# A change to a kernel

A Trainium2 kernel in raw Bass. Each change is traced through the code before it is run; then its result is given, and at the end why.

## The inputs

From the reference program:

~~~python
D_MODEL = 1024
BATCH = 1
SEQ = 256
DEPTH = 2
DEC_BATCH = 8
DEC_SEQ = 4
PAST_LEN = 2048
PAGE_SIZE = 128
N_MIXERS = 2
N_MLSTM_LAYERS = (DEPTH + 1) // 2
N_NSA_LAYERS = DEPTH // 2
NORM_EPS = 1e-6
M_HEADS = 8
M_DK = D_MODEL // 16
M_DV = D_MODEL // M_HEADS
M_CHUNK = 64
M_PROJ = 2 * M_HEADS * M_DK + 2 * M_HEADS * M_DV + 2 * M_HEADS
A_HEADS = 16
A_KV = 4
A_REP = A_HEADS // A_KV
A_DH = D_MODEL // A_HEADS
ROT_DIM = A_DH // 4
ROPE_THETA = 500000.0
CMP_STRIDE = 16
CMP_LEN = 2 * CMP_STRIDE
CMP_HID = A_DH
SEL_BLK = 64
N_SEL = 16
WINDOW = 512
SEL_QBLK = 64
WIN_QBLK = 128
A_QW = A_HEADS * A_DH
A_KVW = 3 * 2 * A_KV * A_DH
A_PROJ = A_QW + A_KVW + 3 * A_HEADS
ATTN_SCALE = A_DH ** -0.5
P_HEADS = 8
P_NKEYS = 128
P_EXPERTS = P_NKEYS * P_NKEYS
P_QDIM = 256
P_TOPK = 16
P_TOK_BLK = 256
kernel_name = 'hybrid_mlstm_nsa_peer_step'
~~~

The reference program's inputs, by name, type and shape:

~~~text
x_prompt: float32 [1, 256, 1024]
x_sample: float32 [8, 4, 1024]
cache_cmp_kv: float32 [1, 160, 128, 2, 4, 64]
cache_sel_kv: float32 [1, 160, 128, 2, 4, 64]
state_win_kv: float32 [1, 8, 512, 2, 4, 64]
state_C: float32 [1, 8, 8, 64, 128]
state_n: float32 [1, 8, 8, 64]
state_m: float32 [1, 8, 8]
page_table: int32 [8, 16]
norm_mix: float32 [2, 1024]
norm_ffn: float32 [2, 1024]
norm_final: float32 [1024]
mlstm_w_in: float32 [1, 1024, 3088]
mlstm_b_i: float32 [1, 8]
mlstm_b_f: float32 [1, 8]
mlstm_head_norm: float32 [1, 1024]
mlstm_w_out: float32 [1, 1024, 1024]
nsa_w_in: float32 [1, 1024, 2608]
nsa_b_gate: float32 [1, 16, 3]
nsa_cmp_w1: float32 [1, 2, 32, 64, 64]
nsa_cmp_b1: float32 [1, 2, 64]
nsa_cmp_w2: float32 [1, 2, 64, 64]
nsa_w_out: float32 [1, 1024, 1024]
peer_w_q: float32 [2, 1024, 2048]
peer_sub_keys: float32 [2, 8, 2, 128, 128]
peer_u: float32 [2, 16384, 1024]
peer_v: float32 [2, 16384, 1024]
~~~

## The kernel

This version passes the check below. Parts that the changes do not touch are left out, as marked.

~~~python
from contextlib import ExitStack
import numpy as np
import concourse.bass as bass
from concourse import mybir
F32 = mybir.dt.float32
I32 = mybir.dt.int32
U32 = mybir.dt.uint32
ALU = mybir.AluOpType
ACT = mybir.ActivationFunctionType
AX = mybir.AxisListType
P = 128
D = 1024
DC = D // P
# ... lines 14 to 17 left out
TILES = [(0, 128), (128, 128), (256, NDEC)]
NT = len(TILES)
# ... lines 20 to 32 left out
def constants():
# ... lines 34 to 42 left out
    put("ident", np.eye(P))
# ... lines 44 to 48 left out
    put("last", (i == P - 1)[:, None] * np.ones((1, P)))
# ... lines 50 to 75 left out
    put("stack32", [[float(p % NDEC == t) for t in range(NDEC)] for p in range(P)])
    head = ("tri", "tri_dec", "mask", "mask_dec", "sel_head", "last", "last_dec", "last_state", "seq_q", "seq_k",
# ... lines 78 to 85 left out
HEAD = ("tri", "tri_dec", "mask", "mask_dec", "sel_head", "last", "last_dec", "last_state", "seq_q", "seq_k",
# ... lines 87 to 124 left out
def norm_stage(nc, name, M, gain_b, gain_in, h):
    with Stage(nc, name) as st:
# ... lines 127 to 134 left out
        groups = [(t, g) for t in range(NT) for g in range(DC // 4)]
        with nc.Block() as block:
            @block.vector
            def _(dve):
                step = Chain(dve, vec)
                for t, (_, n) in enumerate(TILES):
# ... lines 141 to 145 left out
                for t, (_, n) in enumerate(TILES):
# ... lines 147 to 152 left out
            def _(pe):
                for k, (t, g) in enumerate(groups):
# ... lines 155 to 158 left out
                    for c in range(4):
                        mm = pe.transpose(tr[k % 4][:, c, 0:n], h[0:n, t, (4 * g + c) * P:(4 * g + c + 1) * P],
                                          M.ident[0:n, 0:n])
                    mm.then_inc(turned, 1)
            @block.scalar
            def _(act):
                for t, (_, n) in enumerate(TILES):
                    act.wait_ge(mean_ready, t + 1)
                    act.activation(ss[0:n, t:t + 1], ss[0:n, NT + t:NT + t + 1], ACT.Sqrt).then_inc(root_ready, 1)
                for k, (t, g) in enumerate(groups):
# ... lines 169 to 174 left out
def project_stage(nc, name, M, weight, jobs, gain, loads, keep):
    w_view = weight.rearrange("(c p) n -> p c n", p=P)
    with Stage(nc, name) as st:
# ... lines 178 to 181 left out
        def load(sp, j):
            col, n, _, _ = jobs[j]
            sp.dma_start(w[:, j % WRING, :, 0:n], w_view[:, :, col:col + n]).then_inc(w_in[j % WRING], 16)
# ... lines 185 to 195 left out
        for j, (col, n, kind, dst) in enumerate(jobs):
# ... lines 197 to 199 left out
        with nc.Block() as block:
# ... lines 201 to 209 left out
            def _(pe):
                for q, (j, k) in enumerate(outs):
# ... lines 212 to 225 left out
            def _(act):
                for q, (j, k) in enumerate(outs):
                    _, n, kind, dst = jobs[j]
                    place, func, scale = dst(k)
# ... lines 230 to 235 left out
                    act.activation(place, src, func, scale=scale).then_inc(stored, 1)
def mlstm_stage(nc, M, I, O, hid, w_out, w_out_in):
    with Stage(nc, "mx") as outer:
# ... lines 239 to 286 left out
        with Stage(nc, "mr") as st:
# ... lines 288 to 325 left out
            arg_ready, w_ready = st.sem("arg_ready"), st.sem("w_ready")
# ... lines 327 to 332 left out
            pooled, spread, gained, kws_ready = (st.sem(n) for n in ("pooled", "spread", "gained", "kws_ready"))
            cm = {n: M.c(n) for n in ("tri", "tri_dec", "mask", "mask_dec", "sel_head", "last", "last_dec",
# ... lines 335 to 337 left out
            last = [cm["last"], cm["last"], cm["last_dec"]]
            GP = 7
            LOADS = 28
            with nc.Block() as block:
                @block.tensor
                def _(pe):
                    pe.wait_ge(loads_done, 16 * LOADS)
                    def gate_product(t, k):
# ... lines 346 to 349 left out
                        elif k == 1:
                            mm = pe.transpose(ps_a[0:MH, 0:n], g[0:n, t, :], M.ident[0:n, 0:n])
                        elif k == 2:
                            mm = pe.transpose(ps_a[0:n, 0:MH], top_T[:, t, 0:n], M.ident[0:MH, 0:MH])
                        elif k == 3:
                            mm = pe.matmul(ps_a[0:n, 0:MH], last[t][0:n, 0:n], top[0:n, t, :], start=True, stop=True)
                        elif k == 4:
                            mm = pe.transpose(ps_a[0:MH, 0:n], m_all[0:n, t, :], M.ident[0:n, 0:n])
                        elif k == 5:
                            mm = pe.matmul(ps_a[0:n, 0:MH], last[t][0:n, 0:n], m_all[0:n, t, :], start=True, stop=True)
                        else:
                            pe.wait_ge(w_ready, t + 1)
                            if t < 2:
                                mm = pe.matmul(ps_a[:, 0:MH], cm["last"], w_all[:, 0, t, :], start=True, stop=True)
# ... lines 364 to 368 left out
                    for t, (t0, n) in enumerate(TILES):
                        for c in range(4):
                            mm = pe.transpose(ps_kn[t][0:n, c * P:(c + 1) * P], k_T[:, c, t0:t0 + n], M.ident[:, :])
# ... lines 372 to 375 left out
                    for t, (t0, n) in enumerate(TILES):
                        def scores(h):
# ... lines 378 to 385 left out
                            pe.matmul(ps_s[u % 2][0:n, P:P + n], M.ident[0:n, 0:n], mask[t][0:n, 0:n],
                                      start=False, stop=True).then_inc(scored, 1)
                        pe.wait_ge(prep, t + 1)
                        if t == 2:
                            pe.wait_ge(spread, 1)
# ... lines 391 to 423 left out
                    pe.transpose(ps_a[0:5 * MH, 0:P], norm_cols[:], M.ident).then_inc(rows_turned, 1)
                @block.gpsimd
                def _(pool):
# ... lines 427 to 436 left out
                    pool.nop().then_inc(spread, 1)
                    pool.wait_ge(loads_done, 16 * LOADS)
                    for t, (_, n) in enumerate(TILES):
# ... lines 440 to 447 left out
                def carry_of(act, t, h):
# ... lines 449 to 451 left out
                    act.activation(carry[0:n, u % 2, :], ps_n[u % 2][0:n, 2 * P:2 * P + VW], ACT.Copy,
                                   scale=w_all[0:n, 0, t, h:h + 1]).then_inc(carried, 1)
                @block.scalar
                def _(act):
# ... lines 456 to 460 left out
                    def weights(t):
                        n = TILES[t][1]
                        act.wait_ge(arg_ready, t + 1)
                        act.activation(w_all[0:n, :, t, :], arg[0:n, :, t, :], ACT.Exp).then_inc(w_ready, 1)
                    act.wait_ge(az_ready, 1)
                    step(act.activation(z[:, 2], z[:, 1], ACT.Exp, scale=-1.0))
                    act.activation(z[:, 3], z[:, 2], ACT.Ln, bias=1.0).then_inc(l_ready, 1)
                    weights(0)
                    for t, (t0, n) in enumerate(TILES):
# ... lines 470 to 488 left out
                def _(dve):
                    step = Chain(dve, vec)
                    hv = hid[:].rearrange("p t (h v) -> p t h v", h=MH)
                    def gate_answer(t, k):
# ... lines 493 to 524 left out
                        elif k == 7:
# ... lines 526 to 530 left out
                            dve.wait_ge(w_ready, t + 1)
# ... lines 532 to 561 left out
                    def weigh(u):
                        n = TILES[u // MH][1]
                        dve.wait_ge(weighed, u + 1)
                        if u >= 2:
                            dve.wait_ge(summed, u - 1)
                        dve.tensor_tensor(PT[0:n, u % 2, 0:n], ps_s[u % 2][0:n, 0:n], W[0:n, u % 2, 0:n],
                                          ALU.mult).then_inc(probs, 1)
# ... lines 569 to 583 left out
                    for t, (t0, n) in enumerate(TILES):
# ... lines 585 to 591 left out
                    for t, (t0, n) in enumerate(TILES):
                        if t + 1 < NT:
                            gate_answer(t + 1, 0)
                        weigh(t * MH)
                        for h in range(MH):
                            u = t * MH + h
                            hp, hb = h // 2, 64 * (h % 2)
                            if h + 1 < MH:
                                weigh(u + 1)
# ... lines 601 to 665 left out
GRP = 4
RU, RV = 9, 9
COLS = [P, P, P // 4]
NCOL = sum(COLS)
COL0 = [0, P, 2 * P]
# ... lines 671 to 676 left out
SLOTS = 6
# ... lines 678 to 686 left out
def first_beat(slot):
    return 2 * slot + min(max(slot - BRISK[0], 0), BRISK[1] - BRISK[0]) + max(slot - DENSE, 0)
def beats_of(slot):
    return range(first_beat(slot), first_beat(slot + 1))
# ... lines 691 to 701 left out
def tick(clock, work, slot):
    for beat in beats_of(slot):
        clock.now = beat
        next(work, None)
# ... lines 706 to 719 left out
class Shared:
    def __init__(self, nc, st, M, I, O, h, idx, gate, quarter_idx, added):
        self.nc, self.M, self.I, self.O, self.h, self.idx, self.gate = nc, M, I, O, h, idx, gate
# ... lines 723 to 727 left out
        self.side = st.ps("side", [P, 4, 512])
        self.bank = [self.side[:, i] for i in range(4)]
# ... lines 730 to 773 left out
    def norm_turn(self, pe, i, t, g):
        n = TILES[t][1]
        pe.wait_ge(self.h_ready, i + 1)
        for c in range(4):
            mm = pe.transpose(self.bank[g][:, c * n:(c + 1) * n],
                              self.h[0:n, t, (4 * g + c) * P:(4 * g + c + 1) * P], self.M.ident[0:n, 0:n])
# ... lines 780 to 784 left out
class CachedBlocks:
    START = 38
    UNIT = 2 * CSTR
    TILES = 4
    def __init__(self, st, S, first):
        self.S, self.first = S, first
# ... lines 791 to 808 left out
        I = self.S.I
# ... lines 810 to 815 left out
        with self.S.nc.allow_non_contiguous_dma(reason="128 biases"):
# ... lines 817 to 831 left out
    def turn(self, pe, q):
# ... lines 833 to 838 left out
        for l in range(2):
            for a in range(2):
                mm = pe.transpose(self.bank[q % 2][:, (2 * l + a) * P:(2 * l + a + 1) * P], tile[:, k, l, c, a, :],
                                  self.S.M.ident)
# ... lines 843 to 892 left out
    def squash(self, act, b, c):
        act.wait_ge(self.pre_ready, 2 * b + c + 1)
        act.activation(self.hid[:, c, :, 0:N_CMP], self.pre[:, c, :, 0:N_CMP], ACT.Gelu, bias=self.b1[:, c:c + 1]
# ... lines 896 to 934 left out
NP_JOBS = [(AQW + br * 2 * GD, WB) for br in range(3)] + [(AQW + AKVW, 3 * AH), (0, WB), (WB, WB)]
NP_AT = [0, 6, 12, 18, 20, 26]
NP_LEN = [6, 6, 6, 2, 6, 6]
class Projection:
    def __init__(self, st, S):
        self.S = S
# ... lines 941 to 956 left out
    def side(self, t):
        return 0 if t < 2 else 1
    def pe(self, pe, at, beat, t):
        S, s, n = self.S, t // 2, TILES[t][1]
        yield from S.norm_pe(pe, at, beat, 2 * t + 3, t)
        w0 = beat + 8
        for j, (_, cols) in enumerate(NP_JOBS):
# ... lines 964 to 979 left out
    def turn(self, pe, t, k):
        S, n = self.S, TILES[t][1]
# ... lines 982 to 987 left out
        for r in range(4):
# ... lines 989 to 992 left out
            mm = pe.transpose(S.bank[k % 2][:, r * n:(r + 1) * n], src, S.M.ident[0:n, 0:n])
        mm.then_inc(self.turned, 1)
    def act(self, act, at, beat, t):
        S, s, n, t0 = self.S, t // 2, TILES[t][1], TILES[t][0]
# ... lines 997 to 999 left out
        for j, (_, cols) in enumerate(NP_JOBS):
# ... lines 1001 to 1020 left out
    def copy(self, act, t, k):
        S, s, n, t0 = self.S, t // 2, TILES[t][1], TILES[t][0]
# ... lines 1023 to 1029 left out
        act.activation(dst, src, ACT.Copy, scale=ADH ** -0.5 if k < 2 else 1.0).then_inc(self.copied, 1)
    def rotate(self, dve, step, t, x):
# ... lines 1032 to 1037 left out
        for k, (a, b) in enumerate(((x1, cos), (x2, sin), (x2, cos), (x1, sin))):
# ... lines 1039 to 1047 left out
        S, s, n = self.S, t // 2, TILES[t][1]
# ... lines 1049 to 1063 left out
    def load(self, sp, t, k):
        w_in = self.S.I["nsa_w_in"][0].rearrange("(c p) n -> p c n", p=P)
        col, cols = NP_JOBS[k]
        sp.dma_start(self.ring[t // 2][:, k % 2, :, 0:cols], w_in[:, :, col:col + cols]).then_inc(self.S.w_in[k % 2], 16)
    def put_rows(self, sp, t, br):
        S, n, t0, O = self.S, TILES[t][1], TILES[t][0], self.S.O
# ... lines 1070 to 1083 left out
        S, s, n = self.S, t // 2, TILES[t][1]
# ... lines 1085 to 1092 left out
class PromptWork:
    def __init__(self, st, S, proj):
        self.S, self.proj = S, proj
# ... lines 1096 to 1135 left out
    def compress_pe(self, pe, at, beat, t):
        S, n = self.S, 8 * (t + 1)
        for e in range(2):
# ... lines 1139 to 1143 left out
            for c in range(2):
                for kk in range(4):
                    for l in range(2):
                        for a in range(2):
                            at0 = (((c * 4 + kk) * 2 + l) * 2 + a) * n
                            mm = pe.transpose(S.bank[e][:, at0:at0 + n], tile[:, kk, l, c, a, :], S.M.ident[0:n, 0:n])
# ... lines 1150 to 1176 left out
    def compressed_pe(self, pe, at, beat, t):
        S, n = self.S, 8 * t + 7
        q_T, ident = self.proj.q_T[0], S.M.ident
# ... lines 1180 to 1187 left out
        for k in range(4):
# ... lines 1189 to 1193 left out
            for c in range(4):
                mm = pe.transpose(S.bank[1 + k % 2][0:n, c * P:(c + 1) * P], self.cs[:, 4 * k + c, 0:n], ident)
# ... lines 1196 to 1206 left out
    def scores(self, pe, t, u, half):
        S, nk = self.S, P * (t + 1)
# ... lines 1209 to 1215 left out
        s = S.side[:, 0:2].rearrange("p a b -> p (a b)")
        for r in range(AR) if t == 0 else (2 * half, 2 * half + 1):
            pe.matmul(s[:, r * nk:(r + 1) * nk], self.proj.q_T[0][d0:d0 + ADH, g // 2, r, :],
                      self.proj.k_T[d0:d0 + ADH, br - 1, g // 2, 0:nk], start=True, stop=False)
            mm = pe.matmul(s[:, (r + 1) * nk - P:(r + 1) * nk], S.M.ident, S.M.c("causal"), start=False, stop=True)
        if t == 0 or half == 1:
            mm.then_inc(self.scored, 1)
    def turn_e(self, pe, t, u, kt):
        S, nk = self.S, P * (t + 1)
# ... lines 1225 to 1228 left out
        for r in range(AR):
            mm = pe.transpose(S.bank[2][:, r * P:(r + 1) * P], self.e[:, r * nk + kt * P:r * nk + (kt + 1) * P],
                              S.M.ident)
        mm.then_inc(self.e_turned, 1)
    def values(self, pe, t, u):
        S = self.S
# ... lines 1235 to 1264 left out
    def out_pe(self, pe, at, beat, t):
        S = self.S
        for g in range(2):
            yield from at(beat + g)
            pe.wait_ge(self.stored, 8 * t + 8)
            for c in range(4):
                mm = pe.transpose(S.bank[g][:, c * P:(c + 1) * P], self.proj.q[:, (4 * g + c) * P:(4 * g + c + 1) * P],
                                  S.M.ident)
# ... lines 1273 to 1304 left out
    def compress_act(self, act, at, beat, t):
        S, n = self.S, 8 * (t + 1)
# ... lines 1307 to 1315 left out
        for c in range(2):
            act.activation(self.by_block(self.hid, n)[:, AG * c:AG * c + AG, 0:n - 1],
                           self.by_block(self.pre, n)[:, AG * c:AG * c + AG, 0:n - 1], ACT.Gelu,
# ... lines 1319 to 1325 left out
        S, n = self.S, 8 * (t + 1)
# ... lines 1327 to 1335 left out
        S, n = self.S, 8 * t + 7
# ... lines 1337 to 1345 left out
        S, n = self.S, 8 * t + 7
# ... lines 1347 to 1370 left out
    def exps(self, act, t, u):
        S, nk = self.S, P * (t + 1)
# ... lines 1373 to 1377 left out
        s = S.side[:, 0:2].rearrange("p a b -> p (a b)")
# ... lines 1379 to 1405 left out
    def maxima(self, dve, t, u):
        S, nk = self.S, P * (t + 1)
# ... lines 1408 to 1410 left out
        dve.tensor_reduce(self.nmax[:, u % 2], S.side[:, 0:2].rearrange("p a b -> p (a b)")[:, 0:AR * nk].rearrange(
# ... lines 1412 to 1439 left out
        S = self.S
# ... lines 1441 to 1453 left out
        S = self.S
# ... lines 1455 to 1467 left out
        S, proj, n = self.S, self.proj, 8 * (t + 1)
        I = S.I
# ... lines 1470 to 1477 left out
        with S.nc.allow_non_contiguous_dma(reason="128 biases"):
# ... lines 1479 to 1497 left out
class Ranks:
    def __init__(self, st, S):
        self.S = S
# ... lines 1501 to 1523 left out
    def top16(self, dve, values, top, index, groups, chunk):
        vec, n0 = self.vec[0], self.vec[1]
        self.vec[1] = n0 + 5 * groups
        for s in range(5):
            for k in range(groups):
                if s:
                    dve.wait_ge(vec, n0 + (s - 1) * groups + k + 1)
# ... lines 1531 to 1540 left out
        dve.wait_ge(vec, n0 + 5 * groups)
# ... lines 1542 to 1570 left out
    def gates(self, dve, r, n, col):
# ... lines 1572 to 1576 left out
        self.step(dve, dve.tensor_tensor(self.S.gate[:, col:col + n * PTOP].rearrange("p (h k) -> p h k", h=n), e, share,
                                         ALU.mult))
    def dve(self, dve, at, beat, r, n, scored, col, sc, chunk):
        yield from at(beat)
        b = beat
        for _ in self.rank(dve, r, n, scored, sc, chunk):
# ... lines 1583 to 1585 left out
        self.gates(dve, r, n, col)
# ... lines 1587 to 1589 left out
    def place(self, pool, at, beat, r, n, col, chunk):
# ... lines 1591 to 1607 left out
        step(pool.tensor_copy(self.S.idx[:, col:col + n * PTOP].rearrange("p (h k) -> p h k", h=n), part[:, 0, 0:n]))
        pool.nop().then_inc(self.placed, 1)
class RouteWork:
    def __init__(self, st, S, proj, ranks):
        self.S, self.proj, self.ranks = S, proj, ranks
# ... lines 1613 to 1621 left out
    def passes(self, beat, t):
        chunk = self.CHUNK[t]
        span = self.ranks.late(4, chunk) + 3
        return [(beat + self.RANK + span * m, LAYER0_RANKS + 2 * t + m, COL0[t] + 64 * m, chunk) for m in range(2)]
    def length(self, t):
        return self.RANK + 2 * self.ranks.late(4, self.CHUNK[t]) + 8
    def turn_keys(self, pe, k):
        S = self.S
# ... lines 1630 to 1634 left out
        for c in range(4):
            mm = pe.transpose(S.bank[k % 2][:, c * P:(c + 1) * P], self.keys[:, 4 * k + c, :], S.M.ident)
        mm.then_inc(self.keys_turned, 1)
    def pe(self, pe, at, beat, t):
        S = self.S
# ... lines 1640 to 1666 left out
        S = self.S
# ... lines 1668 to 1683 left out
        S = self.S
# ... lines 1685 to 1705 left out
        for first, r, _, chunk in self.passes(beat, t):
            yield from self.ranks.act(act, at, first, r, 4, chunk)
        S.leave(act, self.ranks.expd, LAYER0_RANKS + 2 * t + 2)
    def dve(self, dve, at, step, beat, t):
        S = self.S
# ... lines 1711 to 1713 left out
        for m, (first, r, col, chunk) in enumerate(self.passes(beat, t)):
            yield from self.ranks.dve(dve, at, first, r, 4, 2 * NJ + 1 + NJ * t + 2 * m + 2, col, self.ranks.sc, chunk)
        yield from at(beat + self.length(t))
        S.leave(dve, self.ranks.placed, LAYER0_RANKS + 2 * t + 2)
    def pool(self, pool, at, beat, t):
        for first, r, col, chunk in self.passes(beat, t):
            yield from self.ranks.place(pool, at, first, r, 4, col, chunk)
    def sync(self, sp, t):
        S, I = self.S, self.S.I
# ... lines 1723 to 1733 left out
class DecodeWork:
# ... lines 1735 to 1737 left out
        self.S, self.proj, self.ranks, self.M, self.I, self.h = S, proj, ranks, S.M, S.I, S.h
        self.beat = beat
# ... lines 1740 to 1791 left out
    def last(self, p):
        return PARTS[p][2] == (3 if PARTS[p][0] == 0 else 0)
    def news(self, p):
        return sum(self.last(i) for i in range(p + 1))
    def pool(self, pool, at):
        cached = self.I["cache_sel_kv"][0].rearrange("a (n l) c g d -> (a n) (l c g d)", l=PTOK)
        def load(p):
            _, u, q = PARTS[p]
            for b2 in range(2):
                slot = (2 * p + b2) % SLOTS
                pool.indirect_dma_start(self.rows[:, slot, :], None, cached, bass.IndirectOffsetOnAxis(
                    ap=self.S.quarter_idx[:, q, 2 * u + b2:2 * u + b2 + 1], axis=0)).then_inc(self.landed[slot], 16)
# ... lines 1804 to 1815 left out
    def blocks_pe(self, pe, at):
        S, M = self.S, self.M
        ps, ps_o = self.bank[0], self.bank[1]
        for u in range(4):
# ... lines 1820 to 1834 left out
            pe.transpose(self.bank[2][:, 0:P], self.p[:], M.ident).then_inc(self.b_turned, 1)
# ... lines 1836 to 1841 left out
    def turn(self, pe, p, k):
        e, b2, a = 4 * p + k, k // 2, k % 2
        slot = (2 * p + b2) % SLOTS
        if a == 0:
            if PARTS[p][0] == 0:
                pe.wait_ge(self.landed[slot], 16 * ((2 * p + b2) // SLOTS + 1))
            else:
                pe.wait_ge(self.window_in[slot], 16 * ((2 * (p - 16) + b2) // SLOTS + 1))
# ... lines 1850 to 1853 left out
        for l in range(PTOK):
            mm = pe.transpose(self.bank[0][:, l * P:(l + 1) * P], self.tiles[:, slot, l, 0, a * P:(a + 1) * P],
                              self.M.ident)
# ... lines 1857 to 1866 left out
        br, u, _ = PARTS[p]
# ... lines 1868 to 1873 left out
    def turn_e(self, pe, p):
        pe.wait_ge(self.expd, p + 1)
        s = self.s[:, p % 2, :]
        if self.last(p):
            if p:
                pe.wait_ge(self.extracted, p)
            pe.transpose(self.bank[3][0:NDEC, GD:GD + P], s[:, PROWS:PROWS + NDEC], self.M.ident)
        for l in range(PTOK):
            mm = pe.transpose(self.bank[2][:, l * P:(l + 1) * P], s[:, l * P:(l + 1) * P], self.M.ident)
        mm.then_inc(self.e_turned, 1)
    def values(self, pe, p, half):
        br, u, _ = PARTS[p]
# ... lines 1886 to 1889 left out
        end = self.last(p)
# ... lines 1891 to 1901 left out
    def parts_pe(self, pe, at):
        n, period = len(PARTS), self.PB
        for beat in range(self.PART0, self.PART0 + period * n + 18):
# ... lines 1905 to 1917 left out
            if r == 8 and self.last(p):
                self.new_keys(pe, p)
    def out_pe(self, pe, at):
        M = self.M
        yield from at(self.OUT)
        pe.wait_ge(self.mixed, 1)
        for c in range(DC):
            mm = pe.transpose(self.bank[0][:, c * NDEC:(c + 1) * NDEC], self.parts[:, 0, c * P:(c + 1) * P],
                              M.ident[0:NDEC, 0:NDEC])
# ... lines 1927 to 1938 left out
        M = self.M
# ... lines 1940 to 1977 left out
    def parts_act(self, act, at):
        n, period = len(PARTS), self.PB
        for beat in range(self.PART0, self.PART0 + period * n + 15):
# ... lines 1981 to 1985 left out
            if r == 0 and 0 <= q < n:
# ... lines 1987 to 1989 left out
                if self.last(q):
# ... lines 1991 to 1994 left out
            if r == 0 and 0 <= q < n and self.last(q) and PARTS[q][0] == 0:
# ... lines 1996 to 1998 left out
            if r == 0 and 0 <= q < n:
                act.wait_ge(self.maxed, q + 1)
                width = PROWS + (NDEC if self.last(q) else 0)
# ... lines 2002 to 2005 left out
        M, S, ranks = self.M, self.S, self.ranks
# ... lines 2007 to 2039 left out
        M = self.M
# ... lines 2041 to 2086 left out
    def mask(self, dve, p):
        br, u, _ = PARTS[p]
# ... lines 2089 to 2101 left out
        if self.last(p):
# ... lines 2103 to 2105 left out
    def maxima(self, dve, p):
        width = PROWS + (NDEC if self.last(p) else 0)
# ... lines 2108 to 2126 left out
        br, u, _ = PARTS[p]
# ... lines 2128 to 2142 left out
    def parts_dve(self, dve, at, step):
        n, period = len(PARTS), self.PB
        for beat in range(self.PART0, self.PART0 + period * n + 17):
# ... lines 2146 to 2155 left out
            if r == 2 and 0 <= q < n and self.last(q):
                self.join_scales(dve, step, q)
            if r == 4 and 0 <= q < n and self.last(q):
                self.join_parts(dve, step, q)
    def dve(self, dve, at, step):
        M, S = self.M, self.S
# ... lines 2162 to 2186 left out
    def sync(self, sp):
        S, I, proj = self.S, self.I, self.proj
# ... lines 2189 to 2194 left out
        def load_window(p):
            _, u, _ = PARTS[p]
            sp.wait_ge(self.summed, p - 2)
            for b2 in range(2):
                slot = (2 * p + b2) % SLOTS
                sp.dma_start(self.rows[:, slot, :], window[2 * u + b2].rearrange("(n l) c g d -> n (l c g d)", l=PTOK)
                             ).then_inc(self.window_in[slot], 16)
# ... lines 2202 to 2232 left out
class FirstRoute:
    def __init__(self, st, S, ranks, keys, u_ring, v_ring, h_ps, acc, w_out_in, d_scores):
        self.S, self.ranks, self.w_out_in = S, ranks, w_out_in
# ... lines 2236 to 2253 left out
        S, I = self.S, self.S.I
# ... lines 2255 to 2259 left out
    def turn_hid(self, pe, t, g):
        S, n = self.S, TILES[t][1]
        chunks = range(4 * g, 4 * g + 4) if t < 2 else range(DC)
        bank = self.bank[2 * t + g]
        for k, c in enumerate(chunks):
            mm = pe.transpose(bank[:, k * n:(k + 1) * n], S.h[0:n, t, c * P:(c + 1) * P], S.M.ident[0:n, 0:n])
# ... lines 2266 to 2272 left out
    def turn_keys(self, pe, k):
        for c in range(4):
            mm = pe.transpose(self.bank[k % 2][:, c * P:(c + 1) * P], self.keys[:, 4 * k + c, :], self.S.M.ident)
# ... lines 2276 to 2306 left out
        S, sc_copied = self.S, self.ranks.sc_copied
# ... lines 2308 to 2407 left out
        S = self.S
# ... lines 2409 to 2426 left out
        for t in (1, 2):
            for g in range(2):
                t0, n = TILES[t]
                S.norm_copy(act, t, t, g, self.h_T[:, :, t0:t0 + n])
        self.ranks.softmax(act, 0, 4)
        act.wait_ge(self.added, 6)
    def act_rest(self, act):
        self.store_rest(act, 0)
        self.store(act, 3)
        for j in (2, 3):
            self.copy_scores(act, j)
        self.copy_scores_rest(act, 0)
        self.store_rest(act, 1)
        self.copy_scores_rest(act, 1)
    def side_act(self, act, at):
        S = self.S
        yield from at(8)
        self.store_rest(act, 2)
        yield from at(10)
        self.copy_scores_rest(act, 2)
        for j in range(1, 4):
            yield from at(10 + j)
            act.activation(S.h[NDEC * j:NDEC * j + NDEC, NT - 1, :], S.h[0:NDEC, NT - 1, :], ACT.Copy)
        yield from at(17)
        self.store_rest(act, 3)
        yield from at(19)
        self.copy_scores_rest(act, 3)
        act.activation(self.sc[4], self.bank[1].rearrange("p (c k) -> p c k", c=4), ACT.Copy
                       ).then_inc(self.ranks.sc_copied, 1)
        S.leave(act, self.ranks.sc_copied, 2 * NJ + 1)
    def add(self, dve, t):
        n = TILES[t][1]
        for a in range(2):
            dve.wait_ge(self.summed, 2 * t + a + 1)
            x = self.S.M.x[0:n, t, a * WB:(a + 1) * WB]
            dve.tensor_tensor(x, self.bank[(6, 2, 4)[t] + a][0:n, :], x, ALU.add).then_inc(self.added, 1)
        dve.wait_ge(self.added, 2 * t + 2)
    def dve(self, dve, step):
        S = self.S
        self.add(dve, 0)
        S.norm_square(dve, step, 0, 0)
        S.norm_scale(dve, step, 0, 0, self.gain)
        for k, _ in enumerate(self.ranks.rank(dve, 0, 4, 2, self.sc[0], 4)):
            if k == self.MIDDLE:
                for t in (1, 2):
                    self.add(dve, t)
                    S.norm_square(dve, step, t, t)
            if k == self.MIDDLE + 1:
                for t in (1, 2):
                    S.norm_scale(dve, step, t, t, self.gain)
        self.ranks.gates(dve, 0, 4, COL0[0])
    MIDDLE = 12
    PASSES = [(0, 4, COL0[0]), (1, 4, COL0[0] + 64), (2, 4, COL0[1]), (3, 4, COL0[1] + 64), (4, 2, COL0[2])]
    SCORED = [2, 4, 6, 8, 9]
    def beat(self, r):
        return 1 + 39 * (r - 1)
    def side_dve(self, dve, at):
        for r, n, col in self.PASSES[1:]:
            yield from self.ranks.dve(dve, at, self.beat(r), r, n, self.SCORED[r], col, self.sc[r], 2)
    def softmaxes(self, act, at):
        for r, n, col in self.PASSES[1:]:
            yield from self.ranks.act(act, at, self.beat(r), r, n, 2)
    def pool(self, pool):
        for _ in self.ranks.place(pool, now, 0, 0, 4, COL0[0], 2):
            pass
    def side_pool(self, pool, at):
        for r, n, col in self.PASSES[1:]:
            yield from self.ranks.place(pool, at, self.beat(r), r, n, col, 2)
class SideWork:
    def __init__(self, st, S, u_ring, v_ring, h_ps, acc, w_out_in):
        self.S = S
        q_blk = st.sb("q_blk", [P, DEC_B, 2, 2 * AR * DEC_S])
        d_scores = inside(q_blk[:].rearrange("p b a j -> p (b a j)"), 0, [P, 4, P])
        self.proj = Projection(st, S)
        self.prompt = PromptWork(st, S, self.proj)
        self.ranks = Ranks(st, S)
        self.route = RouteWork(st, S, self.proj, self.ranks)
        keys = (self.route.keys_in, self.route.keys_turned, self.route.keys_copied)
        self.first = FirstRoute(st, S, self.ranks, keys, u_ring, v_ring, h_ps, acc, w_out_in, d_scores)
        self.cached = CachedBlocks(st, S, self.first)
# ... lines 2507 to 2513 stand in the diff
        self.decode = DecodeWork(st, S, self.proj, self.ranks, max(beat, first_beat(DENSE)), q_blk)
    def pool(self, pool, at):
        yield from together(self.first.side_pool(pool, at), self.cached.pool(pool, at))
        for t, (_, second) in enumerate(self.beats):
            yield from self.route.pool(pool, at, second, t)
        yield from self.decode.pool(pool, at)
    def pe(self, pe, at):
        yield from self.first.side_pe(pe, at)
        yield from self.cached.pe(pe, at)
        for t, (first, second) in enumerate(self.beats):
            yield from self.prompt.pe(pe, at, first, t)
            yield from self.route.pe(pe, at, second, t)
        yield from self.decode.pe(pe, at)
    def act(self, act, at):
        yield from together(in_turn(self.first.side_act(act, at), self.cached.act(act, at)),
                            self.first.softmaxes(act, at))
        for t, (first, second) in enumerate(self.beats):
            yield from self.prompt.act(act, at, first, t)
            yield from self.route.act(act, at, second, t)
        yield from self.decode.act(act, at)
    def dve(self, dve, at, step):
        S = self.S
        S.leave(dve, S.h_ready, 3)
        yield from together(self.first.side_dve(dve, at), self.cached.dve(dve, at))
        dve.wait_ge(self.ranks.placed, LAYER0_RANKS)
        S.leave(dve, self.cached.pre_ready, 2 * DEC_B)
        for t, (first, second) in enumerate(self.beats):
            yield from self.prompt.dve(dve, at, step, first, t)
            yield from self.route.dve(dve, at, step, second, t)
        yield from self.decode.dve(dve, at, step)
    def sync(self, sp):
        self.first.sync(sp)
        self.cached.load_weights(sp)
        for t in range(2):
            self.prompt.sync(sp, t)
            self.route.sync(sp, t)
        self.decode.sync(sp)
SHARES = ((0, (3,)), (160, (1, 3)), (300, (3,)), (379, (1, 3)), (470, ()), (556, (1, 3)), (742, ()), (802, (3,)),
          (918, (1, 2, 3)))
def share_of(slot):
    beat = beats_of(slot)[0]
    for first, some in reversed(SHARES):
        if beat >= first:
            return some
def weave_stage(nc, M, I, O, h, idx, gate, quarter_idx, u_ring, w_out_in):
    u_table = I["peer_u"].rearrange("l e d -> (l e) d")
    v_table = I["peer_v"].rearrange("l e d -> (l e) d")
    runs = [(layer, t) for layer in range(2) for t in range(NT)]
    groups = [(s, layer, t, COL0[t] + GRP * j, j == 0, j == COLS[t] // GRP - 1)
              for s, (layer, t) in enumerate(runs) for j in range(COLS[t] // GRP)]
    NGRP, NU = len(groups), len(groups) * GRP
# ... lines 2565 to 2571 stand in the diff
        dot = st.sb("dot", [P, 2, GRP])
        gelu = st.sb("gelu", [P, 2, GRP])
        w = st.sb("w", [P, 2, GRP])
        diag = st.sb("diag", [P, 2 * GRP, P])
        acc = st.ps("acc", [P, 2, 512])
        h_ps = st.ps("h_ps", [P, D])
        h_copied = st.sem("h_copied")
        u_in = [st.sem(f"u_in{i}") for i in range(RU)]
        v_in = [st.sem(f"v_in{i}") for i in range(RV)]
        dotted, gelu_ready, w_ready = (st.sem(n) for n in ("dotted", "gelu_ready", "w_ready"))
        folded = st.sem("folded")
        diag_ready, applied, added = (st.sem(n) for n in ("diag_ready", "applied", "added"))
        work = SideWork(st, Shared(nc, st, M, I, O, h, idx, gate, quarter_idx, added),
                        u_ring, v_ring, h_ps, acc, w_out_in)
        with nc.Block() as block:
            @block.sync
            def _(sp):
                work.sync(sp)
            @block.gpsimd
            def _(pool):
                clock = Clock()
                side = work.pool(pool, clock.at)
                def load_u(i):
                    _, layer, _, col, _, _ = groups[i // GRP]
                    col += i % GRP
                    if i >= RU:
                        pool.wait_ge(dotted, i - RU + 1)
                    pool.indirect_dma_start(u[:, i % RU, :], None, u_table,
                                            bass.IndirectOffsetOnAxis(ap=idx[:, col:col + 1], axis=0),
                                            element_offset=layer * PK * PK * D).then_inc(u_in[i % RU], 16)
                def load_v(i):
                    _, layer, _, col, _, _ = groups[i // GRP]
                    col += i % GRP
                    if i == 0:
                        pool.wait_ge(work.first.projected, 5)
                    if i == RV - 1:
                        pool.wait_ge(work.first.scored, NJ)
                    if i >= RV:
                        if shared[i - RV]:
                            pool.wait_ge(folded, on_dve[i - RV + 1])
                        else:
                            pool.wait_ge(applied, on_pe[i - RV + 1])
                    pool.indirect_dma_start(vrow[:, i % RV, :], None, v_table,
                                            bass.IndirectOffsetOnAxis(ap=idx[:, col:col + 1], axis=0),
                                            element_offset=layer * PK * PK * D).then_inc(v_in[i % RV], 16)
                work.first.pool(pool)
                pool.wait_ge(work.first.summed, 6)
                for i in range(NU + LAG):
                    if i < NU:
                        load_u(i)
                    if i >= LAG:
                        load_v(i - LAG)
                    if i >= RU:
                        tick(clock, side, i - RU)
            @block.vector
            def _(dve):
                clock = Clock()
                step = Chain(dve, work.vec)
                work.first.dve(dve, step)
                side = work.dve(dve, clock.at, step)
                def weigh(g):
                    s, _, _, col, first, _ = groups[g]
# ... lines 2634 to 2639 stand in the diff
                        for k in range(GRP):
                            fold(g - 1, k)
                    if first and s:
                        collect(s - 1, g)
                def fold(g, k):
                    t, i = groups[g][2], GRP * g + k
                    if not shared[i]:
                        return
                    n = on_dve[i]
                    dve.wait_ge(v_in[i % RV], 16 * (i // RV + 1))
                    if n:
                        dve.wait_ge(folded, n)
                    dve.scalar_tensor_tensor(out=M.x[:, t, :], in0=vrow[:, i % RV, :], scalar=w[:, g % 2, k:k + 1],
                                             in1=M.x[:, t, :], op0=ALU.mult, op1=ALU.add).then_inc(folded, 1)
                def collect(s, g):
                    t = runs[s][1]
                    n = TILES[t][1]
                    if t < 2:
                        dve.wait_ge(folded, on_dve[GRP * g])
                    dve.wait_ge(applied, on_pe[GRP * g])
                    dve.tensor_tensor(M.x[0:n, t, :].rearrange("p (a b) -> p a b", a=2), acc[0:n],
# ... lines 2661 to 2667 stand in the diff
                        dve.wait_ge(u_in[i % RU], 16 * (i // RU + 1))
                        if g >= 2 and k == 0:
                            dve.wait_ge(gelu_ready, g - 1)
                        if first and k == 0:
# ... lines 2672 to 2680 stand in the diff
                collect(len(runs) - 1, NGRP)
            @block.scalar
            def _(act):
                clock = Clock()
                side = work.act(act, clock.at)
                def copy_h(s, g):
                    t = runs[s][1]
                    if g:
                        act.wait_ge(dotted, GRP * g)
                    for a in range(2):
                        act.activation(h_ps[:, 512 * a:512 * a + 512], h[:, t, 512 * a:512 * a + 512], ACT.Copy
                                       ).then_inc(h_copied, 1)
                work.first.act(act)
                copy_h(0, 0)
# ... lines 2695 to 2723 stand in the diff
                    if first and s:
                        pe.wait_ge(added, s)
                    for k in range(GRP):
                        i = GRP * g + k
                        if not shared[i]:
                            q = on_pe[i]
                            pe.wait_ge(diag_ready, q + 1)
                            pe.wait_ge(v_in[i % RV], 16 * (i // RV + 1))
                            for a in range(2):
                                mm = pe.matmul(acc[0:n, a, :], diag[:, q % (2 * GRP), 0:n],
                                               vrow[:, i % RV, a * 512:a * 512 + 512],
# ... lines 2735 to 2741 stand in the diff
        self.h_T = None
        self.const = stack.enter_context(nc.sbuf_tensor("const", [P, CONST.shape[1] - HEAD_COLS], F32))
        self.head = None
        self.ident = view(self.const, "ident")
    def c(self, name, rows=None):
        return view(self.head if name in HEAD else self.const, name, rows)
def load_stage(nc, M, I, quarter_idx):
    with Stage(nc, "ld") as st:
        pages = st.sb("pages", [NPAGE, DEC_B], I32)
        pages_f = st.sb("pages_f", [NPAGE, DEC_B])
        row_f = st.sb("row_f", [P, DEC_B])
        ps_rows = st.ps("ps_rows", [P, DEC_B])
        pages_in, pages_ready, rows_ready, vec = (st.sem(n) for n in ("pages_in", "pages_ready", "rows_ready", "vec"))
        loaded = st.sem("loaded")
        cleared = st.sem("cleared")
        with nc.Block() as block:
            @block.vector
            def _(dve):
                dve.memset(M.x[:, NT - 1, :], 0.0).then_inc(cleared, 1)
                step = Chain(dve, vec)
                dve.wait_ge(pages_in, 16)
                dve.tensor_copy(pages_f[:], pages[:]).then_inc(pages_ready, 1)
                dve.wait_ge(rows_ready, 1)
                step(dve.scalar_tensor_tensor(out=row_f[:], in0=ps_rows[:], scalar=float(PAGE // CSTR),
                                              in1=M.c("pos16"), op0=ALU.mult, op1=ALU.add))
                for e in range(4):
                    step(dve.tensor_scalar(quarter_idx[:, e, :], row_f[:], 4.0, float(e), ALU.mult, ALU.add))
            @block.scalar
            def _(act):
                with nc.allow_non_contiguous_dma(reason="128 page numbers"):
                    act.dma_start(pages[:], I["page_table"].rearrange("b k -> k b")).then_inc(pages_in, 16)
            @block.tensor
            def _(pe):
                pe.wait_ge(pages_ready, 1)
                pe.wait_ge(loaded, 64)
                pe.matmul(ps_rows[:], M.c("page_rep"), pages_f[:], start=True, stop=True).then_inc(rows_ready, 1)
            @block.sync
            def _(sp):
                sp.dma_start(M.x[:, 0:2, :], I["x_prompt"][0].rearrange("(t p) d -> p t d", p=P)).then_inc(loaded, 16)
                sp.wait_ge(cleared, 1)
                sp.dma_start(M.x[0:NDEC, 2, :], I["x_sample"].rearrange("b s d -> (b s) d")).then_inc(loaded, 16)
                sp.dma_start(M.const[:], I["const"][:, HEAD_COLS:]).then_inc(loaded, 16)
                sp.dma_start(M.head[:], I["const"][:, 0:HEAD_COLS]).then_inc(loaded, 16)
                sp.wait_ge(loaded, 64)
def final_stage(nc, M, I, O):
    with Stage(nc, "fi") as st:
        gain_b = st.sb("gain", [P, D])
        y = st.sb("y", [P, NT, D])
        sq = st.sb("sq", [P, 2, D])
        ss = st.sb("ss", [P, 3, NT])
        gain_in, vec, mean_ready, root_ready, y_ready, saved = (
            st.sem(n) for n in ("gain_in", "vec", "mean_ready", "root_ready", "y_ready", "saved"))
        with nc.Block() as block:
            @block.sync
            def _(sp):
                sp.dma_start(gain_b[:], I["norm_final"].partition_broadcast(P)).then_inc(gain_in, 16)
                for t, (t0, n) in enumerate(TILES):
                    sp.wait_ge(y_ready, t + 1)
                    out = O["y_p"][0, t0:t0 + n] if t < 2 else O["y_s"].rearrange("b s d -> (b s) d")
                    sp.dma_start(out, y[0:n, t, :]).then_inc(saved, 16)
                sp.wait_ge(saved, 16 * NT)
            @block.scalar
            def _(act):
                for t, (_, n) in enumerate(TILES):
                    act.wait_ge(mean_ready, t + 1)
                    act.activation(ss[0:n, 0, t:t + 1], ss[0:n, 1, t:t + 1], ACT.Sqrt).then_inc(root_ready, 1)
            @block.vector
            def _(dve):
                step = Chain(dve, vec)
                for t, (_, n) in enumerate(TILES):
                    step(dve.tensor_tensor_reduce(sq[0:n, t % 2, :], M.x[0:n, t, :], M.x[0:n, t, :], 1.0, 0.0,
                                                  ALU.mult, ALU.add, ss[0:n, 0, t:t + 1]))
                    dve.tensor_scalar(ss[0:n, 1, t:t + 1], ss[0:n, 0, t:t + 1], 1.0 / D, EPS,
                                      ALU.mult, ALU.add).then_inc(mean_ready, 1)
                dve.wait_ge(gain_in, 16)
                for t, (_, n) in enumerate(TILES):
                    dve.wait_ge(root_ready, t + 1)
                    step(dve.reciprocal(ss[0:n, 2, t:t + 1], ss[0:n, 0, t:t + 1]))
                    dve.scalar_tensor_tensor(out=y[0:n, t, :], in0=M.x[0:n, t, :], scalar=ss[0:n, 2, t:t + 1],
                                             in1=gain_b[0:n, :], op0=ALU.mult, op1=ALU.mult).then_inc(y_ready, 1)
def program(nc, I, O):
    with ExitStack() as stack:
        M = Memory(nc, stack)
# ... lines 2825 to 2850 left out
    arrays, I, O = {}, {}, {}
# ... lines 2852 to 2854 left out
        I[name] = nc.dram_tensor(f"in_{name}_dram", a.shape, mybir.dt.from_np(a.dtype), kind="ExternalInput").ap()
# ... lines 2856 to 2860 left out
~~~

## The check

Each version is built for the chip and then run in the instruction-level simulator with its race detector on. The run must end, and the outputs must be finite and agree with the reference within bounds. A version can fail by a data race, a semaphore race, a deadlock, NaN or inf, wrong values, a read of memory that it has not written, or a refusal by the build. The simulator fills memory that was never written with NaN and refuses most reads of bytes that still belong to an earlier tile.

## Change 1, to the kernel above

~~~diff
--- before.py
+++ after.py
@@ -2507,7 +2507,7 @@
         self.vec = st.sem("side_vec")
         self.beats, beat = [], 0
         for t in range(2):
-            beat = max(beat, first_beat(COL0[t] + P + GRP) + 4)
+            beat = max(beat, first_beat(COL0[t] + P + 2 * GRP) + 4)
             self.beats.append((beat, beat + self.prompt.length(t) + 2))
             beat = self.beats[t][1] + self.route.length(t) + 4
         assert self.beats[0][0] >= self.cached.START + DEC_B * self.cached.UNIT + 10
@@ -2565,7 +2565,7 @@
     shared = [groups[i // GRP][2] < 2 and i % GRP in share_of(i - i % GRP) for i in range(NU)]
     on_pe = [i - sum(shared[0:i]) for i in range(NU + 1)]
     on_dve = [sum(shared[0:i]) for i in range(NU + 1)]
-    LAG = 6
+    LAG = 10
     with Stage(nc, "g") as st:
         v_ring = st.sb("vrow", [P, RV * D])
         u, vrow = inside(u_ring, 0, [P, RU, D]), inside(v_ring, 0, [P, RV, D])
@@ -2634,6 +2634,8 @@
                     dve.wait_ge(gelu_ready, g + 1)
                     if g >= 2:
                         dve.wait_ge(diag_ready, on_pe[GRP * (g - 1)])
+                        if on_dve[GRP * (g - 1)]:
+                            dve.wait_ge(folded, on_dve[GRP * (g - 1)])
                     dve.tensor_tensor(w[:, g % 2, :], gelu[:, g % 2, :], gate[:, col:col + GRP], ALU.mult
                                       ).then_inc(w_ready, 1)
                     if g:
@@ -2661,7 +2663,7 @@
                                       M.x[0:n, t, :].rearrange("p (a b) -> p a b", a=2), ALU.add).then_inc(added, 1)
                 for g, (s, _, t, col, first, last) in enumerate(groups):
                     if first and g:
-                        weigh(g - 1)
+                        weigh(g - 2)
                     for k in range(GRP):
                         i = GRP * g + k
                         row = u[:, i % RU, :]
@@ -2672,9 +2674,10 @@
                             dve.wait_ge(h_copied, 2 * (s + 1))
                         dve.tensor_tensor_reduce(row, row, h_ps[:], 1.0, 0.0, ALU.mult, ALU.add,
                                                  dot[:, g % 2, k:k + 1]).then_inc(dotted, 1)
-                        if g and k == 0 and not first:
-                            weigh(g - 1)
+                        if g >= 2 and k == 0 and not first:
+                            weigh(g - 2)
                         tick(clock, side, i)
+                weigh(NGRP - 2)
                 weigh(NGRP - 1)
                 for k in range(GRP):
                     fold(NGRP - 1, k)
@@ -2695,29 +2698,33 @@
                 work.first.act_rest(act)
                 for slot in range(GRP):
                     tick(clock, side, slot)
-                for g, (s, _, t, col, first, last) in enumerate(groups):
-                    base = M.ident if t < 2 else M.c("stack32")
-                    n = TILES[t][1]
-                    act.wait_ge(dotted, GRP * (g + 1))
-                    act.activation(gelu[:, g % 2, :], dot[:, g % 2, :], ACT.Gelu).then_inc(gelu_ready, 1)
-                    if last and s + 1 < len(runs):
-                        copy_h(s + 1, g + 1)
-                    act.wait_ge(w_ready, g + 1)
+                def spread(i):
+                    t = groups[i // GRP][2]
+                    base, n, q = M.ident if t < 2 else M.c("stack32"), TILES[t][1], on_pe[i]
+                    if q >= 2 * GRP:
+                        act.wait_ge(applied, q - 2 * GRP + 1)
+                    act.activation(diag[:, q % (2 * GRP), 0:n], base, ACT.Copy,
+                                   scale=w[:, i // GRP % 2, i % GRP:i % GRP + 1]).then_inc(diag_ready, 1)
+                for g in range(NGRP + 1):
+                    if g < NGRP:
+                        s, _, _, _, _, last = groups[g]
+                        act.wait_ge(dotted, GRP * (g + 1))
+                        act.activation(gelu[:, g % 2, :], dot[:, g % 2, :], ACT.Gelu).then_inc(gelu_ready, 1)
+                        if last and s + 1 < len(runs):
+                            copy_h(s + 1, g + 1)
+                    if g:
+                        act.wait_ge(w_ready, g)
                     for k in range(GRP):
                         i = GRP * g + k
-                        if not shared[i]:
-                            q = on_pe[i]
-                            if q >= 2 * GRP:
-                                act.wait_ge(applied, q - 2 * GRP + 1)
-                            act.activation(diag[:, q % (2 * GRP), 0:n], base, ACT.Copy, scale=w[:, g % 2, k:k + 1]
-                                           ).then_inc(diag_ready, 1)
+                        if g and not shared[i - GRP]:
+                            spread(i - GRP)
                         tick(clock, side, i + GRP)
             @block.tensor
             def _(pe):
                 clock = Clock()
                 work.first.pe(pe)
                 side = work.pe(pe, clock.at)
-                for slot in range(GRP + 1):
+                for slot in range(2 * GRP + 1):
                     tick(clock, side, slot)
                 for g, (s, _, t, col, first, last) in enumerate(groups):
                     n = TILES[t][1]
@@ -2735,7 +2742,7 @@
                                                start=first and on_pe[i] == on_pe[GRP * g],
                                                stop=last and all(shared[i + 1:GRP * g + GRP]))
                             mm.then_inc(applied, 1)
-                        tick(clock, side, i + GRP + 1)
+                        tick(clock, side, i + 2 * GRP + 1)
 class Memory:
     def __init__(self, nc, stack):
         self.x = stack.enter_context(nc.sbuf_tensor("x", [P, NT, D], F32))
~~~

### Trace

**Step 1. The hunks.**
- Side start: `first_beat(COL0[t] + P + GRP) + 4` uses `2 * GRP`. Slots 132 and 260 become 136 and 264.
- `LAG` goes from 6 to 10: distance on the Pool queue between `load_u(i)` and `load_v(i - LAG)`.
- `weigh`: for g >= 2 it also waits `folded >= on_dve[GRP*(g-1)]`.
- Vector loop: group g calls `weigh(g - 2)`, and the tail calls `weigh(NGRP - 2)` and then `weigh(NGRP - 1)`.
- Scalar loop: NGRP + 1 trips. Trip g does the Gelu of g and `copy_h`, waits `w_ready >= g`, and spreads group g-1 into `diag`.
- Tensor loop: 9 opening ticks instead of 5, then slot `i + 2*GRP + 1`.
- No tile changes shape. The rings stay u 9, vrow 9, w 2, gelu 2, dot 2, diag 8.

**Step 2. Counts.** `COLS` = 128, 128, 32 gives 32, 32 and 8 groups per tile, so NGRP = 144 and NU = 576. Runs start at groups 0, 32, 64, 72, 104 and 136. Every run has at least 8 groups, and `weigh(g - 2)` at a `first` always has g >= 32.

**Step 3. Scalar and Vector cycle, first trips.** Vector: dots 0..7 need no Gelu. At g = 2 it waits `gelu_ready >= 1`, does dot 8, then `weigh(0)`. Scalar: trip 0 needs `dotted >= 4`, does the Gelu of 0, and spreads nothing because `g` is 0. Trip 1 needs `dotted >= 8` and then `w_ready >= 1`, which is `weigh(0)` after dot 8. Dot 8 needs only `gelu_ready >= 1`, so the start closes.

**Step 4. A run border.** At trip 31 Scalar waits `dotted >= 128`, does the Gelu, and calls `copy_h(1, 32)` before its `w_ready >= 31` wait. Vector at g = 32 calls `weigh(30)` (needs `gelu_ready >= 31`) and then waits `h_copied >= 4`. The copy precedes the w wait, so there is no cycle here.

**Step 5. Last trips.** Scalar trip 143 waits `w_ready >= 143`, which is `weigh(142)` in the new tail. Trip 144 skips the Gelu, waits `w_ready >= 144`, and spreads items 572..575. `shared[i - GRP]` stays within 575. `weigh(143)` needs `gelu_ready >= 144`, already issued in trip 143. The final `collect` waits for `applied` of all PE items. The extra ticks use `next(work, None)`, which tolerates an exhausted generator.

**Step 6. Pool and the v ring.** Could LAG = 10 starve a fold? `fold(G)` runs in `weigh(G+1)` after dot 4G+12. It needs v row 4G+3, loaded at Pool trip 4G+13, after `load_u(4G+13)` with `dotted >= 4G+5`. That is satisfied. `load_v(j)` needs item j-9 used. At Pool trip i that is item i-19, whose fold follows a dot no later than i-7, and u row i-7 is already issued. The old figures were item i-15 and also dot i-7. No circular wait.

**Step 7. Tensor ticks.** `diag` of item i is now written just before Scalar tick i+8, and Tensor ticks i+9 after applying it. Formerly these were i+4 and i+5. `spread(i)` waits `applied >= q - 7`, an item no later than i-8. By then Tensor has passed at most tick i and Scalar tick i+7, the same gap of seven as before. `collect` at a border g runs at Vector slot 4g+8 before its tick. It needs item 4g-1, reached by Tensor after tick 4g+7. The order of side work against main work is preserved.

**Step 8. Buffers reused.**
- `gelu[g%2]`: trip g overwrites what `weigh(g-2)` read. Scalar waited `w_ready >= g-1` in trip g-1, which closes it.
- `dot[g%2]`: `dve.wait_ge(gelu_ready, g - 1)` covers the Gelu of g-2.
- `w[g%2]` against spreads: `diag_ready >= on_pe[GRP*(g-1)]` covers group g-2.
- `w[g%2]` against folds: `fold(g-2)` was issued in `weigh(g-1)`, and the new `folded` wait covers it.
- `diag`: the `applied` wait is kept.

**Step 9. Read after write of w on Vector.** `fold(g-1)` reads what `weigh(g-1)` wrote, and no line in `fold` waits on `w_ready`. The Trainium skill's page "VectorE: DVE Perf Modes" warns that the drain does not make a same-engine read-after-write safe. Formerly `gelu_ready >= g+1` implied that Scalar had passed `w_ready >= g`. Now it implies only `w_ready >= g-1`. Does another line replace it? The new `folded` wait includes the last fold of g-2, issued after the w write of `weigh(g-1)` on a strict FIFO queue. It covers the case where group g-2 has a shared item.

**Step 10. Groups whose predecessor has no fold.** Group 0: `weigh(0)` follows dot 8 and `fold(0,3)` follows dot 12. Between them come ticks 8..11, from beat 16 up, inside rank pass 1 (`beat(1)` = 1). `top16` waits on its own `vec` increments there, and from beat 20 on it waits for operations that were issued after `weigh(0)`. Group 72: group 71 is decode rows and is unshared. `weigh(72)` follows dot 296 and the first fold follows dot 300, with four side ticks and at least four dots between. The return to `(3,)` at beat 802 has the same form. Whether a completion wait falls in those ticks lies in left-out lines of `PromptWork` and `DecodeWork`. This remains the open place.

**Step 11. M.x and the side start.** Tile 0 is collected in `weigh(32)`, at Vector slot 136, before that slot's tick. Side work starts at `first_beat(136) + 4`, later. Tile 1: `weigh(64)` at slot 264, likewise. Decode rows: `weigh(72)` at slot 296. Decode starts no earlier than the end of both prompt tiles, the second of which begins beyond slot 264. `collect` waits for `folded` and `applied` of its run.

**Step 12. Layer 1 deadlines.** `load_u(288)` reads `idx` column 0 after Pool tick 278, so placement must end before that. The start moves by four slots, eight beats at two per slot. The share table changes at 300, 379, 470, 556, 742 and 802, which fits `first_beat(132)` = 300 and `first_beat(260)` = 556 with 36 brisk beats. Tile 0 would then end near 565 against a deadline near 593, and tile 1 near 811 against about 868. The decode deadline rests on unseen constants. An eight-beat move looks affordable.

**Step 13. Weighing.** No deadlock follows from the printed waits, and all operand forms are the old ones. The riskiest new access is `fold`'s read of `w` one group after its write. It is closed by the new `folded` wait for consecutive shared groups, and by side-work waits at the few share transitions. The forecast is a pass, with a same-engine race at a transition as the main doubt and the decode deadline second.

Verdict before the run: it passes the check (chance of passing: 66 in 100).

### Result

The version passed the check. It also gave the right result on a Trainium2 chip.

## Why change 1 passed

A near version failed with a data race:

~~~text
RaceCondition: Single-core race (core 0)
WRITE(g_w) without proper synchronization with prior op READ(g_w) which is DVE instruction #702, but this WRITE is only synchronized with DVE instructions through #698.
Prior Instruction I-7866 : DVE TensorScalarPtr wait:S[g_folded]>=11 out=[dt.float32@x_set:[[3072, 128], [1, 1024]]] in=[dt.float32@g_vrow_set+2048:[[9216, 128], [1, 1024]], dt.float32@g_w_set+7:[[8, 128], [1, 1]], dt.float32@x_set:[[3072, 128], [1, 1024]]] op0=AluOpType.mult reverse0=False op1=AluOpType.add reverse1=False apply_transpose=False is_tensor_scalar_addr=False is_scalar_tensor_tensor=True is_tensor_tensor_scan=False negate_second_output=False  update:S[g_folded]++1
[cut]
~~~

From that version to this one:

~~~diff
--- before.py
+++ after.py
@@ -2635,4 +2635,6 @@
                     if g >= 2:
                         dve.wait_ge(diag_ready, on_pe[GRP * (g - 1)])
+                        if on_dve[GRP * (g - 1)]:
+                            dve.wait_ge(folded, on_dve[GRP * (g - 1)])
                     dve.tensor_tensor(w[:, g % 2, :], gelu[:, g % 2, :], gate[:, col:col + GRP], ALU.mult
                                       ).then_inc(w_ready, 1)
~~~

The easiest break is the reuse of `w[:, g % 2, :]`. `weigh(g)` overwrites what `fold(g - 2)` reads, and those folds are issued inside `weigh(g - 1)`.

In the passing kernel `weigh(g - 1)` came after dot 4g. Dots 4g+1 to 4g+3 followed, and Scalar's `act.wait_ge(dotted, GRP * (g + 1))` preceded the Gelu, so `gelu_ready >= g + 1` covered the folds. Now `weigh(g - 1)` comes after dot 4g+4. The Gelu of g needs only dots up to 4g+3, so that chain misses them. `diag_ready` counts only spreads.

The added `dve.wait_ge(folded, on_dve[GRP * (g - 1)])` covers every fold through group g-2. The near version lacks it. Its message names a fold waiting `S[g_folded]>=11` and reading `g_w_set+7`: slot 1, k = 3. With one shared item per group this is group 11. The writer is likely `weigh(13)`, where the new wait asks for 12.

The deciding rule comes from the message: a Vector write must be synchronized with the earlier Vector read of the same bytes, here by a wait that covers it. The Trainium skill's page "VectorE: DVE Perf Modes" warns about same-engine read-after-write. The near version on a chip: not run.

The trace in hindsight. The forecast was right. Step 8 decided it: "the new `folded` wait covers it" is the write after `fold(g-2)` that the near version got wrong. It did not say why the old chain stopped covering it. Step 13 ranked the read after write of `w` as riskiest; for consecutive shared groups `fold`'s own `dve.wait_ge(folded, n)` already closes that, also in the near version. Steps 10 and 12 rested on left-out lines for side-work waits, run lengths and deadlines. The pass settles, for the checker, the doubts about group 0, the share transitions and the decode deadline.

To carry over. When a consumer call is delayed by one group in a software pipeline, recount for each two-slot buffer whether the semaphore chain that covered the last readers still includes them, same-engine readers too. Here the folds moved behind the last dot that the Gelu waits for.
